# A change to a kernel

A Trainium2 kernel in raw Bass. Each change is traced through the code before it is run; then its result is given, and at the end why.

## The inputs

From the reference program:

~~~python
D_MODEL = 1024
BATCH = 1
SEQ = 256
DEPTH = 2
N_A_LAYERS = DEPTH // 2
N_B_LAYERS = DEPTH - N_A_LAYERS
CONV_WIDTH = 31
DIFF_HEADS = 8
DIFF_HEAD_DIM = 64
DIFF_V_DIM = 2 * DIFF_HEAD_DIM
ROT_DIM = DIFF_HEAD_DIM // 4
ROPE_THETA = 500000.0
Q_BLOCK = 128
MEM_TOKENS = 256
MEM_HEADS = 4
MEM_HEAD_DIM = D_MODEL // MEM_HEADS
FFN_HIDDEN = -(-(8 * D_MODEL) // (3 * 256)) * 256
RMS_EPS = 1e-6
LN_EPS = 1e-5
SUBLN_EPS = 1e-5
DEPTH_2 = 1
HEAD_DIM = 64
N_HEADS = D_MODEL // HEAD_DIM
NSA_HEADS = N_HEADS // 2
SWA_HEADS = N_HEADS - NSA_HEADS
NSA_KV = 2
NSA_GROUP = NSA_HEADS // NSA_KV
SWA_KV = 2
SWA_GROUP = SWA_HEADS // SWA_KV
MIX_WIDTH = (NSA_HEADS + SWA_HEADS) * HEAD_DIM
SWA_WINDOW = 128
NSA_WINDOW = 512
CMP_LEN = 32
CMP_STRIDE = 16
CMP_HIDDEN = 256
SLC_BLOCK = 64
SLC_TOPK = 16
NSA_BRANCHES = 3
BAND_QBLOCK = 128
SLC_QCHUNK = 64
D_FF = 2816
CONV_WIDTH_2 = 3
ROPE_THETA_2 = 10000.0
NEG = -1e30
BIG = 1e9
IN_WIDTH = int(sum(IN_SIZES))
def setup_inputs(seed=0):
    out = dict(first_inputs(seed))
    for name, value in second_inputs(seed + 1).items():
        if name != "x":
            out[name + "_2"] = value
    return out
def setup_inputs(seed=0):
    import zlib
    import numpy as np
    out = dict(_drawn_inputs(seed))
    spreads = {}
    factors = {'norm_mix': 3.047,
     'norm_mem': 8.0,
     'conv_b_pw1': 4.466,
     'conv_ln_b': 3.877,
     'kv_norm': 3.374,
     'diff_lambda_q1': 3.781,
     'diff_lambda_k1': 5.542,
     'diff_lambda_q2': 2.847,
     'diff_lambda_k2': 5.1,
     'diff_subln_g': 3.686,
     'swa_sinks_2': 4.062,
     'conv_b_2': 3.345}
    for name, (base, spread) in spreads.items():
        noise = np.random.default_rng([zlib.crc32(name.encode()), seed]).standard_normal(out[name].shape)
        drawn = base * np.exp(spread * noise) if base else spread * noise
        out[name] = __import__('jax').numpy.asarray(drawn.astype(out[name].dtype))
    for name, factor in factors.items():
        out[name] = (out[name] * factor).astype(out[name].dtype)
    return out
~~~

## The kernel

This version passes the check below. Parts that the changes do not touch are left out, as marked.

~~~python
import concourse.bass as bass
from concourse import mybir
from contextlib import ExitStack, contextmanager
import math
import numpy as np
F32 = mybir.dt.float32
F32R = mybir.dt.float32r
BF16 = mybir.dt.bfloat16
I32 = mybir.dt.int32
U32 = mybir.dt.uint32
ALU = mybir.AluOpType
ACT = mybir.ActivationFunctionType
AX_X = mybir.AxisListType.X
P = 128
D = 1024
S = 256
NT = S // P
DC = D // P
FF = 2816
FC = FF // P
KC = 8
MB = 256
# ... lines 23 to 43 left out
PLAN = [
    ("pw1", 8, 8), ("memk", 4, 4), ("memv", 8, 8), ("pw2", 4, 4),
    ("memq0", 4, 4), ("attn_mem0", 0, 4), ("memo0", 4, 4), ("gu0", 22, 22), ("down0", 12, 4),
    ("diffk", 4, 4), ("diffq", 4, 4), ("diffv", 4, 4), ("memk1", 4, 0), ("attn_diff", 0, 8), ("diffo", 4, 4),
# ... lines 48 to 51 left out
WHOLE = ("memk", "memv", "memk1")
T0, G0, L0 = {}, {}, {}
_t = _g = _l = 0
for _name, _nt, _ng in PLAN:
    T0[_name], G0[_name], L0[_name] = _t, _g, _l
# ... lines 57 to 60 left out
WHOLE_TILES = [T0[_n] + _k for _n in WHOLE for _k in range(NTILES[_n])]
WHOLE0, WHOLE1 = T0["memk"], T0["memv"] + NTILES["memv"]
SWA_KEYS, SWA_VALUES = T0["win"] + 6, T0["winv"]
WIDTHS = {SWA_KEYS: P, SWA_VALUES: P + 24}
def split_before(t):
    return t - sum(w < t for w in WHOLE_TILES)
CONSTS = [
    ("g_mix0", 8), ("g_mem0", 8), ("g_ffn0", 8), ("g_kv", 8), ("g_mix1", 8), ("g_mem1", 8), ("g_ffn1", 8),
    ("g_final", 8), ("b_pw1", 16), ("w_dw", DC * CONV), ("b_dw", 8), ("ln_g", 8), ("ln_b", 8), ("b_pw2", 8),
    ("g_sub", 1), ("lam", 256), ("g_pre2", 8), ("g_post2", 8), ("g_out2", 8), ("pe", 32), ("cmp_w2", 256),
# ... lines 71 to 81 left out
GAIN_ROWS = {"g_post2": NCONST, "g_fpost2": NCONST + D}
# ... lines 83 to 128 left out
def build(nc, weights, consts, x_in, mem_in, positions, out):
    ctx = ExitStack()
    with ctx:
        def sb(name, shape, dt=F32, where=ctx):
            return where.enter_context(nc.sbuf_tensor(name, shape, dt))
        def sem(name):
            return ctx.enter_context(nc.semaphore(name))
        raw = [sb(f"raw{j}", [P, KC, MB]) for j in range(2)]
# ... lines 137 to 142 left out
        held = [sb(f"held{j}", [P, KC, MB]) for j in range(2)]
# ... lines 144 to 146 left out
        MEM = sb("MEM", [P, DC, S])
        EW = sb("EW", [P, 2, 2, 2 * S])
        FH = sb("FH", [P, FC, S], F32R)
# ... lines 150 to 178 left out
        Ohi, Olo = FH[:, 0:8, :], FH[:, 8:16, :]
# ... lines 180 to 192 left out
        gain_rows = {"g_post2": MEM[:, 4:8, :], "g_fpost2": MEM[:, 0:4, :]}
# ... lines 194 to 196 left out
        acc = [ctx.enter_context(nc.psum_tensor(f"acc{j}", [P, 2, S], F32)) for j in range(2)]
# ... lines 198 to 201 left out
        turned_of = [PT, MEM[:, 0:4, :].rearrange("p (b a) s -> p b (a s)", b=2)]
        halves = lambda bank: bank.rearrange("p (a b) -> p a b", a=2)
        late_part = {2: halves(sc[:, 2, :]), 3: halves(sc[:, 3, :])}
        out_sums = [halves(sc[:, 0, :]), halves(sc[:, 1, :]), acc[0][:, :, :], acc[1][:, :, :]]
# ... lines 206 to 208 left out
        second_tp = acc[1][:, :, :].rearrange("p a b -> p (a b)")
        last_rows = [acc[1][:, 0, :], sc[:, 0, 0:S]]
        raw_loaded = [sem(f"raw_loaded{j}") for j in range(2)]
# ... lines 212 to 218 left out
        held_loaded = [sem(f"held_loaded{j}") for j in range(2)]
        hi_out, lo_dve = sem("hi_out"), sem("lo_dve")
        tile_done, acc_free = sem("tile_done"), sem("acc_free")
        s_given, s_taken, s_sq, s_h = sem("given"), sem("taken"), sem("sq_ready"), sem("h_ready")
        stat_ready, rt_ready, spread_ready, st_used = (sem(n) for n in ("stat_ready", "rt_ready", "spread_ready", "st_used"))
        gain_loaded, first_tap, late_free = sem("gain_loaded"), sem("first_tap"), sem("late_free")
# ... lines 225 to 233 left out
        rows_loaded, x_turned, h_turned = sem("rows_loaded"), sem("x_turned"), sem("h_turned")
        prod_ready, prod_used, conv_share = sem("prod_ready"), sem("prod_used"), sem("conv_share")
        dve_chain, act_chain, pool_chain = sem("dve_chain"), sem("act_chain"), sem("pool_chain")
        given = Steps(s_given, [("lam", 1), ("ln_sq", 4), ("ln", 4), ("rope", 1), ("gu0", 11), ("sub", 4), ("gu1", 11),
                                ("z", 2), ("post", 4), ("up2", 22)])
        taken = Steps(s_taken, [("x0", 4), ("lam", 1), ("pw1", 4), ("ln", 4), ("pw2", 4), ("rope", 1),
                                ("attn_mem0", 4), ("memo0", 4), ("gu0", 22), ("down0", 4), ("sub", 4), ("diffo", 4),
                                ("attn_mem1", 4), ("memo1", 4), ("gu1", 22), ("down1", 4), ("z0", 1), ("gates", 1), ("z1", 1),
                                ("outn", 8), ("post", 4), ("up2", 22)])
        sq = Steps(s_sq, [("mix0", 4), ("ln", 4), ("pw2", 4), ("memo0", 4), ("down0", 4), ("attn_diff", 8), ("diffo", 4),
                          ("memo1", 4), ("down1", 4), ("attn_nsa", 8), ("wout", 4), ("post", 4), ("down2", 5)])
        h = Steps(s_h, [("x0", 4), ("ln", 4), ("pw2", 4), ("attn_mem0", 4), ("memo0", 4), ("gu0", 11),
                        ("down0", 4), ("sub", 4), ("diffo", 4), ("attn_mem1", 4), ("memo1", 4), ("gu1", 11), ("down1", 4),
                        ("z", 2), ("outn", 8), ("post", 4), ("up2", 11)])
        NORMS = ["mix0", "ln_mu", "ln_var", "mem0", "ffn0", "attn1", "sub", "mem1", "ffn1", "final", "pre2", "out2"]
        N0 = {name: k for k, name in enumerate(NORMS)}
        RT = {"sub": 0, "out2": 1, "attn1": 2, "pre2": 3, "post2": 1, "fpre2": 0, "fpost2": 2}
        IN_COLUMNS = ["sub", "fpre2"]
        SQ_OF = {"mix0": "mix0", "ln_var": "ln", "mem0": "pw2", "ffn0": "memo0", "attn1": "down0", "mem1": "diffo", "ffn1": "memo1",
                 "final": "down1", "pre2": "down1"}
        joined = Steps(pairs_joined, [("mem0", 3), ("ffn0", 3), ("attn1", 3), ("mem1", 3), ("ffn1", 3), ("final", 2), ("pre2", 2 + 2)])
        JOINED_BEHIND = {"pw2": "mem0", "memo0": "ffn0", "down0": "attn1", "diffo": "mem1", "memo1": "ffn1", "down1": "final"}
# ... lines 256 to 259 left out
        def rot_chunks(name, k):
            return 1 if T0[name] + k == SWA_KEYS else 2
# ... lines 262 to 324 left out
        ATTN = {"attn_mem0": mem_units(0), "attn_diff": diff_units(), "attn_mem1": mem_units(1),
# ... lines 326 to 337 left out
        def tiles_done(name):
            return T0[name] + NTILES[name]
        block = ctx.enter_context(nc.Block())
        @block.sync
        def _(sp):
            cols = lambda ap: ap.rearrange("(c p) t -> p c t", p=P)
            gains = C0["b_pw1"][0]
            sp.dma_start(cst[:, 0:gains], consts[:, 0:gains]).then_inc(gain_loaded, 16)
            tile_of = lambda t: weights[t].rearrange("p (k m) -> p k m", k=KC)
            for p in range(4):
                k = slice(2 * p, 2 * p + 2)
                sp.dma_start(raw[0][:, k, :], tile_of(0)[:, k, :]).then_inc(head_loaded[p] if p < 3 else raw_loaded[0], 16)
            sp.dma_start(raw[1][:, :, :], tile_of(1)).then_inc(raw_loaded[1], 16)
            sp.dma_start(cst[:, gains:NCONST], consts[:, gains:NCONST]).then_inc(cst_loaded, 16)
            sp.dma_start(PT[:, 0, 0:S].bitcast(I32), positions.partition_broadcast(P)).then_inc(pos_loaded, 16)
            def load(i, j):
                t = tile_of(2 * i + j) if isinstance(i, int) else \
                    weights[bass.ds(2 * i + j, 1)].rearrange("o p (k m) -> p (o k) m", k=KC)
                sp.dma_start(raw[j][:, :, :], t).then_inc(raw_loaded[j], 16)
            def behind_split(first, end, done=1):
                with sp.Fori(first // 2 + done, end // 2 + 1) as i:
                    for j in range(2):
                        sp.wait_ge(lo_dve, 2 * i + (j - 1 - (first - split_before(first))))
                        load(i, j)
            def behind_whole(first, end):
                with sp.Fori(first // 2 + 1, end // 2 + 1) as i:
                    for j in range(2):
                        sp.wait_ge(tile_done, 2 * i + (j - 1))
                        load(i, j)
            late = T0["memk1"]
            for j in range(2):
                sp.wait_ge(lo_dve, 1 + j)
                load(1, j)
            sp.dma_start(MEM[:, :, :], cols(mem_in)).then_inc(mem_loaded, 16)
            behind_split(0, WHOLE0, 2)
            sp.wait_ge(tile_done, T0["pw1"] + 8)
            for j in range(2):
                sp.dma_start(held[j][:, :, :], tile_of(T0["memv"] + 6 + j)).then_inc(held_loaded[j], 16)
            behind_whole(WHOLE0, WHOLE1 - 4)
            for j in range(2):
                sp.wait_ge(tile_done, T0["memv"] + 4 + j + 1)
                sp.sem_inc(raw_loaded[j], 16)
                load(WHOLE1 // 2, j)
            behind_split(WHOLE1, late - 2)
# ... lines 382 to 388 stand in the diff
                    sp.wait_ge(x_final, 2 * tt + half + 1)
                    sp.dma_start(out[tt * P:(tt + 1) * P, half * 2 * S:(half + 1) * 2 * S].rearrange("p (a b) -> p a b", a=2),
                                 M2[:, 4 * tt + 2 * half:4 * tt + 2 * half + 2, :]).then_inc(out_done, 16)
            sp.wait_ge(out_done, 4 * 16)
        @block.gpsimd
        def _(pool):
            pc = Chain(pool, pool_chain)
            with pc.loop(DC + 2, 4, 2) as i:
                for b in range(2):
                    pool.wait_ge(prod_ready, 2 * i + (b - 3))
                    n = CONV_ACT[b] // 2
                    while n > 1:
                        lo, up = products[b][:, 0:n, :], products[b][:, n:2 * n, :]
                        pc.link(pool.tensor_tensor(out=lo, in0=lo, in1=up, op=ALU.add))
                        n //= 2
                    first, second = products[b][:, 0:1, :], products[b][:, 1:2, :]
                    if b == 0:
                        pool.tensor_tensor(out=batch_sum, in0=first, in1=second, op=ALU.add).then_inc(prod_used, 1)
                    else:
                        pc.link(pool.tensor_tensor(out=first, in0=first, in1=second, op=ALU.add))
                        pool.wait_ge(prod_used, i)
                        pool.wait_ge(conv_done, i - 1)
                        pool.tensor_tensor(out=pool_sum, in0=batch_sum, in1=first, op=ALU.add).then_inc(conv_share, 1)
                        pool.wait_ge(conv_share, i)
            pool.wait_ge(s_sq, sq.at("memo0"))
            pool.memset(E[:, :, :, :], 0.0).then_inc(turned_zero, 1)
        @block.tensor
        def _(pe):
            ident = C("ident")
            def three(dst, w, wl, x, xl, first, last):
                pe.matmul(dst, w, x, start=first, stop=False)
                pe.matmul(dst, w, xl, start=False, stop=False)
                return pe.matmul(dst, wl, x, start=False, stop=last)
            def tile_in(t):
                pe.wait_ge(lo_dve, t + 1)
# ... lines 424 to 435 stand in the diff
            def whole(j, name, i, per, k, turned=False, src=None, between=None):
                t = T0[name] + k
                if src is None:
                    pe.wait_ge(raw_loaded[j], 16 * (per // 2) * i + 16 * (t // 2 + 1))
                else:
                    pe.wait_ge(held_loaded[j], 16)
                src = raw[j] if src is None else src
                pe.wait_ge(acc_free, per * i + (G0[name] + k + 1))
                for m in range(2):
                    o = slice(m * P, (m + 1) * P)
                    if m and between:
                        between()
                    for c in range(KC):
                        w, x = src[:, c, :], MEM[:, c, :]
                        mm = pe.matmul(acc[j][:, m, :], x[:, o] if turned else w[:, o], w if turned else x,
                                       start=c == 0, stop=c == KC - 1)
                mm.then_inc(tile_done, 1)
            def columns(j, xhi, xlo, m, ks=range(KC), turned=False, first=True, last=True, to=None, width=MB):
                o = slice(m * P, (m + 1) * P)
                for k in ks:
                    w, wl, x, xl = whi[j][:, k, :], wlo[j][:, k, :], xhi[:, k, :], xlo[:, k, :]
                    a, z = first and k == ks[0], last and k == ks[-1]
                    dst = (acc[j] if to is None else to)[:, m, :]
                    if turned:
                        n = slice(0, width)
                        mm = three(dst[:, n], x[:, o], xl[:, o], w[:, n], wl[:, n], a, z)
# ... lines 462 to 468 stand in the diff
                    start = 1
                    if name != "pw1":
                        tile_in(L0[name])
                    if not norm_name:
                        pe.wait_ge(acc_free, G0[name] + 1)
                    if h.n[source] == 4:
                        for p in range(4):
                            if before_pair:
                                before_pair(p)
                            pe.wait_ge(s_h, h.at(source, p + 1))
                            if name == "pw1":
                                if p < 3:
                                    pe.wait_ge(lo_head, p + 1)
                                else:
                                    tile_in(L0[name])
                            for m in range(2):
                                mm = columns(0, xhi, xlo, m, range(2 * p, 2 * p + 2), first=p == m == 0, last=p == 3 and m == 1, to=to)
                    else:
                        pe.wait_ge(s_h, h.at(source))
                        for m in range(2):
                            mm = columns(0, xhi, xlo, m, to=to)
                    mm.then_inc(tile_done, 1)
                    def stats(of, src=SQ):
                        if of in joined.first:
                            pe.wait_ge(pairs_joined, joined.at("pre2", 3) if of == "final" else joined.at(of))
                        else:
                            pe.wait_ge(s_sq, sq.at(SQ_OF[of]))
                        norm_stats(of, src, chunks=2 if of in joined.first else DC)
                    if norm_name and norm_name != "fpre2":
# ... lines 498 to 503 stand in the diff
                        stats("pre2", SQF)
                    if norm_name == "fpre2":
                        spread("fpre2", [(tt, st[:, tt * P:(tt + 1) * P]) for tt in range(NT)])
                turns = NTILES[name] // 2 - (name == "win")
                spans = ((1, 2), (2, turns)) if norm_name else ((start, turns),)
                for begin, end in spans:
                  if begin == end:
                      continue
                  with loop(pe, end, begin) as i:
                    for j in range(2):
                        tile_in(2 * i + (L0[name] + j))
                        pe.wait_ge(acc_free, 2 * i + (G0[name] + j + (0 if norm_name and begin == 1 and j == 0 else 1)))
                        for m in range(2):
                            mm = columns(j, xhi, xlo, m, turned=turned)
                        mm.then_inc(tile_done, 1)
            def down(name, source, turned=False):
                def group(i, g, follow=False):
                    pe.wait_ge(acc_free, 2 * i + (G0[name] + g + 1))
                    for part in range(3):
                        j = (3 * g + part) % 2
                        ks = range(8 * part, min(8 * part + 8, FC))
                        tile_in(6 * i + (L0[name] + 3 * g + part))
                        for some in (ks[:4], ks[4:]):
                            if follow:
                                pe.wait_ge(s_h, h.at(source, some[-1] // 2 + 1))
                            for m in range(2):
                                for k in some:
                                    o = slice(m * P, (m + 1) * P)
                                    if turned:
                                        dst = last_rows[m] if i == g == 1 else acc[g][:, m, :]
                                        mm = three(dst, FH[:, k, o], FL[:, k, o], whi[j][:, k - 8 * part, :],
                                                   wlo[j][:, k - 8 * part, :],
                                                   k == 0 and (m == 0 or i == g == 1), k == FC - 1 and (m == 1 or i == g == 1))
                                        continue
                                    mm = three(acc[g][:, m, :], whi[j][:, k - 8 * part, o], wlo[j][:, k - 8 * part, o],
                                               FH[:, k, :], FL[:, k, :], m == k == 0, m == 1 and k == FC - 1)
                        mm.then_inc(tile_done, 1)
# ... lines 541 to 558 left out
            def group_stats(name, g):
                norm_name, columns_of = {"attn_diff": ("sub", lambda slot: slot), "attn_nsa": ("out2", lambda slot: slot // 4)}[name]
                slot = [u["slot"] for u in ATTN[name] if u["group"] == g][0] - (Q_SLOT if name == "attn_nsa" else 0)
                pe.wait_ge(s_sq, sq.at(name, g + 1))
                if g == 0:
                    pe.wait_ge(st_used, N0[norm_name])
# ... lines 565 to 600 left out
            def nsa_values(u, n):
                qt, c = u["qt"], u["c"]
                for b in range(2):
                    for kt in range(qt + 1):
                        for m in range(2):
                            r = slice(64 * m, 64 * m + 64)
                            pe.matmul(acc[0][r, 0, qt * P:(qt + 1) * P], V2[:, kt, b * P + 64 * m:][:, 0:64],
                                      turned_of[n % 2][:, b, m * S + kt * P:][:, 0:P], start=b == kt == 0, stop=False)
                for m in range(2):
                    r = slice(64 * m, 64 * m + 64)
                    mm = pe.matmul(acc[0][r, 0, qt * P:(qt + 1) * P], VCm[32 * c:32 * c + 32, 64 * m:64 * m + 64],
                                   CT[32 * c:32 * c + 32, (2 * qt + m) * P:(2 * qt + m + 1) * P], start=False, stop=True)
                return mm
            def attention(name, steps={}, between={}, between_step=None):
# ... lines 615 to 617 left out
                for s in range(len(units) + 3):
# ... lines 619 to 658 left out
                    if s >= 3 and units[s - 3]["kind"] != "cmp":
# ... lines 660 to 665 left out
                        for (rows, c0, w), v, (kn, p0, pw), first, last in u.get("PV", ()):
                            dst = acc[g % 2 if "mem" in name else 0][:, :, :].rearrange("p a b -> p (a b)")
# ... lines 668 to 671 left out
                    while summed < 8 and s >= ends[summed] + 7 and (name == "attn_diff" or s == 18):
# ... lines 673 to 682 left out
            stage("pw1", Hhi, Hlo, source="x0", norm_name="mix0")
# ... lines 684 to 687 left out
            def value_tile(k, between=None):
                whole(k % 2, "memv", 0, 8, k, turned=True, src=held[k % 2] if k >= 6 else None, between=between)
# ... lines 690 to 701 left out
            stage("pw2", Ohi, Olo, source="ln")
            pe.wait_ge(consts_ready, 1)
            for layer, before in ((0, "pw2"), (1, "diffo")):
                stage(f"memq{layer}", Hhi, Hlo, source=before, norm_name=f"mem{layer}")
                pe.wait_ge(acc_free, G0[f"attn_mem{layer}"] + 2)
                attention(f"attn_mem{layer}")
                stage(f"memo{layer}", Ohi, Olo, source=f"attn_mem{layer}")
                stage(f"gu{layer}", Hhi, Hlo, source=f"memo{layer}", norm_name=f"ffn{layer}")
                down(f"down{layer}", f"gu{layer}")
                if layer == 1:
                    break
                stage("diffk", Hhi, Hlo, source="down0", norm_name="attn1")
                stage("diffq", H2hi, H2lo)
                to_tokens("attn1")
                stage("diffv", Hhi, Hlo, turned=True)
                pe.wait_ge(acc_free, G0["attn_diff"] + 2)
                pe.wait_ge(rot_used, ROT0["win"])
# ... lines 719 to 730 stand in the diff
            columns(0, Hhi, Hlo, 0).then_inc(tile_done, 1)
            tile_in(L0["win"] + 7)
            pe.wait_ge(acc_free, G0["win"] + 8)
            for m in range(2):
                mm = columns(1, Hhi, Hlo, m)
            mm.then_inc(tile_done, 1)
            to_tokens("pre2")
            tile_in(L0["winv"])
            pe.wait_ge(acc_free, G0["winv"] + 1)
            for m in range(2):
                mm = columns(0, Hhi, Hlo, m, turned=True, width=WIDTHS[SWA_VALUES])
            mm.then_inc(tile_done, 1)
            def hidden_part(n):
                kv, j = n // 2, (T0["cmp"] + n) % 2
# ... lines 745 to 751 left out
                for k in range(KC):
                    z = [FHf[:, (2 * kv + l) * 480 + (8 * (n % 2) + k) * ROWS:][:, 0:ROWS] for l in range(2)]
                    mm = three(acc[1][0:ROWS, 0, :], z[0], z[1], whi[j][:, k, :], wlo[j][:, k, :],
                               n % 2 == k == 0, n % 2 == 1 and k == KC - 1)
                mm.then_inc(tile_done, 1)
            def sparse_values(m):
# ... lines 758 to 760 left out
                mm = columns(T0["wins"] % 2, Hhi, Hlo, m, turned=True, to=acc[1])
                if m:
                    mm.then_inc(tile_done, 1)
# ... lines 764 to 785 left out
            def heads_part(t, heads, dst, ms=range(2)):
                hi, lo = out_weights[t]
                tile_in(L0["wout"] + t)
                for k, c in enumerate(heads):
                    for m in ms:
                        o = slice(m * P, (m + 1) * P)
                        mm = three(dst[:, m - ms[0], :], Ohi[:, c, o], Olo[:, c, o], hi[:, c, :], lo[:, c, :],
# ... lines 793 to 807 left out
            def nsa_part(t):
# ... lines 809 to 816 left out
                heads_part(t, (0, 1, 2, 3), out_sums[t]).then_inc(tile_done, 1)
            attention("attn_nsa", {5: turn_hidden, 7: compressed, 8: lambda: pe.wait_ge(cmp_ready, 1),
# ... lines 819 to 849 left out
            meanwhile(14, acc[0][:, 0, 0:P])
            stage("up2", Hhi, Hlo, source="post", norm_name="fpre2", before_pair=sums_turned)
            down("down2", "up2", turned=True)
        @block.scalar
        def _(act):
            ac = Chain(act, act_chain)
            def split(load, j, done=None, between=None, width=MB):
                act.wait_ge(raw_loaded[j], load)
                if done is not None:
                    act.wait_ge(tile_done, done)
                act.activation(whi[j][:, 0:HALF, 0:width], raw[j][:, 0:HALF, 0:width], ACT.Copy).then_inc(hi_out, 1)
                if between:
                    between()
                act.activation(whi[j][:, HALF:KC, 0:width], raw[j][:, HALF:KC, 0:width], ACT.Copy).then_inc(hi_out, 1)
            def out_weight_half(t, half):
                tt = T0["wout"] + t
                k = slice(half * HALF, (half + 1) * HALF)
                if not half:
                    act.wait_ge(raw_loaded[t % 2], 16 * (tt // 2 + 1))
                    act.wait_ge(tile_done, T0["wins"] + 1)
                act.activation(out_weights[t][0][:, k, :], raw[t % 2][:, k, :], ACT.Copy).then_inc(hi_out, 1)
            def ahead(name, i, per, k, last=False, between=None):
                t = T0[name] + k
                if not last and not (isinstance(i, int) and per * i + t + 2 in WHOLE_TILES):
                    split(16 * (per // 2) * i + 16 * (t // 2 + 2), (T0[name] + k) % 2, per * i + (t + 1), between,
                          WIDTHS.get(t + 2, MB) if isinstance(i, int) and i == 0 else MB)
# ... lines 876 to 891 left out
            def last_down():
                for t in range(4):
# ... lines 894 to 896 left out
                    if t < 3:
                        act.wait_ge(rows_scaled, t + 1)
                        square_sums("fpost2", t, [acc[t % 2][:, tt, :] for tt in range(NT)])
# ... lines 900 to 902 left out
                    act.wait_ge(tile_done, T0["down2"] + 3 * t + 3)
# ... lines 904 to 943 left out
            def as_it_is(name, k):
                at, n = ROT_SLOT[name] + 2 * k, rot_chunks(name, k)
                act.wait_ge(tile_done, T0[name] + k + 1)
                src = first_acc if k == 0 and name != "diffq" else acc[k % 2][:, :, :]
# ... lines 948 to 958 left out
            def late_keys(k):
                act.wait_ge(tile_done, T0["memk1"] + k + 1)
                act.activation(pair(MKV, DC + 2 * k), acc[1][:, :, :], ACT.Copy).then_inc(late_free, 1)
# ... lines 962 to 995 left out
            def attention(name, steps={}):
# ... lines 997 to 1017 left out
                for s in range(len(units) + 5):
# ... lines 1019 to 1047 left out
                    if s >= 5 and units[s - 5]["last"]:
                        g = units[s - 5]["group"]
                        acc_out(name, g)
                        if "mem" in name:
                            act.activation(Ohi[:, 2 * g:2 * g + 2, :], A[:, 2 * g:2 * g + 2, :], ACT.Copy).then_inc(s_taken, 1)
                        else:
                            slot = units[s - 5]["slot"]
                            to = slot - (Q_SLOT if name == "attn_nsa" else 0)
                            if name == "attn_nsa":
                                act.activation(Ohi[:, to, :], A[:, slot, :], ACT.Copy, scale=C("g_out2", to, 1)).then_inc(s_taken, 1)
# ... lines 1058 to 1063 left out
            for p in range(4):
# ... lines 1065 to 1068 left out
                else:
                    act.wait_ge(raw_loaded[0], 16)
                act.activation(pair(whi[0], 2 * p), pair(raw[0], 2 * p), ACT.Copy).then_inc(hi_out if p % 2 else hi_head, 1)
            for p in range(4):
                act.activation(pair(SQ, 2 * p), pair(X, 2 * p), ACT.Square).then_inc(s_sq, 1)
            split(16, 1)
# ... lines 1075 to 1116 left out
            def key_tile(k):
                act.wait_ge(tile_done, T0["memk"] + k + 1)
                act.activation(pair(MKV, 2 * k), acc[k % 2][:, :, :], ACT.Copy).then_inc(acc_free, 1)
            def value_tile(k):
                act.wait_ge(tile_done, T0["memv"] + k + 1)
                act.activation(pair(MKV, 2 * DC + 2 * k), acc[k % 2][:, :, :], ACT.Copy).then_inc(acc_free, 1)
# ... lines 1123 to 1141 left out
            pw2 = 16 * (T0["pw2"] // 2 + 1)
# ... lines 1143 to 1146 left out
            split(pw2, 0)
            split(pw2, 1)
            value_tile(6)
            for p in range(4):
# ... lines 1151 to 1153 left out
                act.activation(Ohi[:, 2 * p:2 * p + 2, :], SQ[:, 2 * p:2 * p + 2, :], ACT.Copy).then_inc(s_taken, 1)
# ... lines 1155 to 1158 left out
            act.activation(rope_s[:, :], TG[:, 0, 0:S], ACT.Sin)
            act.activation(rope_c[:, :], TG[:, 1, 0:S], ACT.Sin).then_inc(s_taken, 1)
            def gain_row(name):
                at = GAIN_ROWS[name]
                act.dma_start(gain_rows[name], consts[:, at:at + D].rearrange("p (a b) -> p a b", a=4)).then_inc(rows_loaded, 16)
            for layer in range(2):
                plain(f"memq{layer}")
                attention(f"attn_mem{layer}")
                residual(f"memo{layer}", 2, [(Hhi, f"g_ffn{layer}")])
                ffn(f"gu{layer}", ACT.Silu)
                if layer == 1:
                    break
                residual("down0", 6, [(Hhi, "g_kv"), (H2hi, "g_mix1")])
# ... lines 1172 to 1187 stand in the diff
                act.wait_ge(s_given, given.at("z", kv + 1))
                act.activation(FHf[:, 2 * kv * 480:(2 * kv + 1) * 480], ZT, ACT.Copy).then_inc(s_taken, 1)
            plain("win")
            acc_out("winv", 0)
            act.activation(gates[:, :, :], V2[:, :, 3 * P:3 * P + 24], ACT.Sigmoid).then_inc(s_taken, 1)
            ahead("winv", 0, 1, 0)
            def hidden_act():
                act.wait_ge(mix_out, 2)
                for kv in range(2):
                    act.activation(SG[0:ROWS, kv, :], TG[0:ROWS, kv, 2:2 + S], ACT.Gelu_apprx_tanh).then_inc(hid_ready, 1)
                ahead("cmp", 0, 4, 3)
            def first_blocks_done():
                window_blocks(1)
# ... lines 1201 to 1207 left out
            attention("attn_nsa", {1: first_blocks_done, 2: lambda: ahead("cmp", 0, 4, 1), 3: lambda: ahead("cmp", 0, 4, 2),
# ... lines 1209 to 1211 left out
            up = 16 * (T0["up2"] // 2 + 1)
# ... lines 1213 to 1216 left out
            split(up, 0, T0["wout"] + 1)
            for t in range(4):
                acc_out("wout", t)
                square_sums("post2", t, [M2[:, 4 * tt + t, :] for tt in range(NT)])
                if t == 1:
                    split(up, 1, T0["wout"] + 2)
# ... lines 1223 to 1228 left out
            gain_row("g_fpost2")
# ... lines 1230 to 1232 left out
        def _(dve):
# ... lines 1234 to 1236 left out
            def lower(j, after, between=None, width=MB):
                n = slice(0, width)
                dve.wait_ge(hi_out, after + (-1))
                dve.tensor_tensor(out=wlo[j][:, 0:HALF, n], in0=raw[j][:, 0:HALF, n], in1=f(whi[j][:, 0:HALF, n]),
                                        op=ALU.subtract)
                if between:
                    between()
                dve.wait_ge(hi_out, after)
                dve.tensor_tensor(out=wlo[j][:, HALF:KC, n], in0=raw[j][:, HALF:KC, n], in1=f(whi[j][:, HALF:KC, n]),
                                  op=ALU.subtract).then_inc(lo_dve, 1)
            def out_weight_half(t, half):
                k = slice(half * HALF, (half + 1) * HALF)
                dve.wait_ge(hi_out, 2 * split_before(T0["wout"] + t) + half + 1)
                ins = dve.tensor_tensor(out=out_weights[t][1][:, k, :], in0=raw[t % 2][:, k, :], in1=f(out_weights[t][0][:, k, :]),
# ... lines 1251 to 1253 left out
            def ahead(name, i, per, k, last=False, between=None):
                t = T0[name] + k + 2
                if not last and not (isinstance(i, int) and per * i + t in WHOLE_TILES):
                    lower((T0[name] + k) % 2, 2 * per * i + 2 * (split_before(t) + 1), between,
                          width=WIDTHS.get(t, MB) if isinstance(i, int) and i == 0 else MB)
            def tile(name, i, per, k):
                dve.wait_ge(tile_done, per * i + (T0[name] + k + 1))
# ... lines 1261 to 1307 left out
            def gain_row(name, t):
                return gain_rows[name][:, t, :].unsqueeze(1).broadcast_to((P, NT, MB))
# ... lines 1310 to 1320 left out
            def last_down():
                dve.wait_ge(rows_loaded, 2 * 16)
                for t in range(4):
# ... lines 1324 to 1334 left out
                    dve.tensor_tensor(out=M2[:, t::4, :], in0=acc[t % 2][:, :, :], in1=gain_row("g_fpost2", t), op=ALU.mult)                        .then_inc(rows_scaled, 1)
# ... lines 1336 to 1338 left out
                    dve.sem_inc(acc_free, 1)
                    if t == 1:
                        ahead("down2", i, 6, ks[-1])
            def residual(name, per, outs):
                for start, stop in [(0, 2)]:
                    with loop(dve, stop, start) as i:
                        for g in range(2):
# ... lines 1346 to 1352 left out
                            if name == "pw2":
                                dve.scalar_tensor_tensor(out=pair(X, c)[:, 0, :], in0=acc[g][:, 0, :], scalar=col("b_pw2", c),
                                                         in1=pair(X, c)[:, 0, :], op0=ALU.add, op1=ALU.add)
                                dve.scalar_tensor_tensor(out=pair(X, c)[:, 1, :], in0=acc[g][:, 1, :], scalar=col("b_pw2", c + 1),
                                                         in1=pair(X, c)[:, 1, :], op0=ALU.add, op1=ALU.add).then_inc(acc_free, 1)
                            else:
                                dve.tensor_tensor(out=pair(X, c), in0=acc[g][:, :, :], in1=pair(X, c), op=ALU.add)\
# ... lines 1360 to 1383 left out
            def first_turn(eng_loop, norm_name):
                return ((0, 1), (1, eng_loop)) if norm_name and eng_loop > 1 else ((0, eng_loop),)
            def evacuate(name, i, j, ins, norm_name, more=None, between=False):
                tile(name, i, 2, j)
                if norm_name and j == 0 and isinstance(i, int) and i == 0:
                    ahead(name, i, 2, j)
                    norm(norm_name)
# ... lines 1391 to 1401 left out
            def times_r(dst, j, first=False):
                src = first_acc if first else acc[j][:, :, :]
# ... lines 1404 to 1418 left out
            def project(name, dst, norm_name=None):
                turns = first_turn(NTILES[name] // 2, norm_name)
                for start, stop in turns:
                    links = 0 if start or not norm_name else NORM_LINKS
                    with ch.loop(stop, links, start) as i:
                        for j in range(2):
                            evacuate(name, i, j, times_r(pair(dst, 4 * i + 2 * j), j, norm_name and not start and j == 0), norm_name)
# ... lines 1426 to 1428 left out
            def ffn(name, norm_name):
                up = TU[:, :, 2:2 + S]
                for start, stop in first_turn(11, norm_name):
                    with loop(dve, stop, start) as i:
                        evacuate(name, i, 0, times_r(TG[:, :, 2:2 + S], 0, not start), norm_name)
# ... lines 1434 to 1437 left out
                        evacuate(name, i, 1, times_r(up, 1), norm_name)
# ... lines 1439 to 1455 left out
            def conv_ffn(name, norm_name):
                up = E[:, 1, :, :]
                for start, stop in first_turn(11, norm_name):
                    with ch.loop(stop, 3 + 4 + (0 if start else SUM_LINKS), start) as i:
# ... lines 1460 to 1465 left out
                        if not start:
                            sum_columns(norm_name, "post", rt[:, RT[norm_name], 0:NT]).then_inc(rt_ready, 1)
                            tile(name, 0, 2, 0)
                            ahead(name, 0, 2, 0)
                            dve.wait_ge(spread_ready, IN_COLUMNS.index(norm_name) + 1)
# ... lines 1471 to 1477 left out
                        else:
                            evacuate(name, i, 0, times_r(TG[:, :, 2:2 + S], 0), norm_name, gate_conv, between=True)
                        if start:
# ... lines 1481 to 1483 left out
                            evacuate(name, i, 1, times_r(TU[:, :, 2:2 + S], 1), norm_name, up_conv, between=True)
# ... lines 1485 to 1516 left out
            def attention(name, steps={}):
                units, u0 = ATTN[name], U0[name]
                def copy_out(s):
                    if 4 <= s < len(units) + 4 and units[s - 4]["last"]:
                        n, g = u0 + s - 4, units[s - 4]["group"]
                        a = acc[(G0[name] + g) % 2 if "mem" in name else 0]
# ... lines 1523 to 1527 left out
                def out_rest(s):
                    if name == "attn_nsa" and 6 <= s and units[s - 6]["last"]:
# ... lines 1530 to 1532 left out
                        dve.scalar_tensor_tensor(out=Olo[:, to, :], in0=A[:, slot, :], scalar=C("g_out2", to, 1),
                                                 in1=f(Ohi[:, to, :]), op0=ALU.mult, op1=ALU.subtract).then_inc(s_h, 1)
                for s in range(len(units) + 6):
# ... lines 1536 to 1597 left out
                    if "mem" in name and s >= 6:
                        g = units[s - 6]["group"]
                        dve.wait_ge(s_taken, taken.at(name, g + 1))
                        dve.tensor_tensor(out=Olo[:, 2 * g:2 * g + 2, :], in0=A[:, 2 * g:2 * g + 2, :],
                                          in1=f(Ohi[:, 2 * g:2 * g + 2, :]), op=ALU.subtract).then_inc(s_h, 1)
# ... lines 1603 to 1607 left out
            dve.sem_inc(conv_done, 1)
            dve.sem_inc(prod_used, 1)
            dve.sem_inc(conv_share, 1)
            dve.sem_inc(acc_free, 2)
            for p in range(4):
# ... lines 1613 to 1618 left out
                dve.tensor_tensor(out=pair(wlo[0], 2 * p), in0=pair(raw[0], 2 * p), in1=f(pair(whi[0], 2 * p)), op=ALU.subtract)\
                    .then_inc(lo_head if p < 3 else lo_dve, 1)
            lower(1, 4)
# ... lines 1622 to 1651 left out
            def pw1_tile(t):
                tile("pw1", 0, 8, t)
                dst, src = (TU, acc[1]) if t % 2 else (TG, acc[0] if t else first_acc)
# ... lines 1655 to 1710 left out
            dve.sem_inc(st_used, 1)
# ... lines 1712 to 1720 left out
            def ln_rest(p):
                dve.wait_ge(s_taken, taken.at("ln", p + 1))
                dve.tensor_tensor(out=Olo[:, 2 * p:2 * p + 2, :], in0=SQ[:, 2 * p:2 * p + 2, :],
                                  in1=f(Ohi[:, 2 * p:2 * p + 2, :]), op=ALU.subtract).then_inc(s_h, 1)
# ... lines 1725 to 1734 left out
            for k, part in enumerate(TWO_PI):
                link(dve.scalar_tensor_tensor(out=r0, in0=turn, scalar=-part, in1=ang if k == 0 else r0,
# ... lines 1737 to 1745 left out
            def values(name, dst, norm_name):
                to_tokens(norm_name)
                for start, stop in ((0, 1), (1, 2)):
                    with loop(dve, stop, start) as i:
                        for j in range(2):
                            tile(name, i, 2, j)
                            for tt in range(NT):
                                ins = dve.tensor_scalar(dst(i, j, tt), acc[j][:, tt, :], rt[:, RT[norm_name], tt:tt + 1], None, op0=ALU.mult)
# ... lines 1754 to 1757 left out
            for layer in range(2):
                project(f"memq{layer}", A, f"mem{layer}")
                dve.wait_ge(acc_free, G0[f"attn_mem{layer}"] + 2)
                attention(f"attn_mem{layer}")
                residual(f"memo{layer}", 2, [(Hhi, Hlo, f"g_ffn{layer}")])
                ffn(f"gu{layer}", f"ffn{layer}")
                if layer == 1:
                    break
                residual("down0", 6, [(Hhi, Hlo, "g_kv"), (H2hi, H2lo, "g_mix1")])
                ahead("diffk", 0, 4, 0)
                norm("attn1")
                tables("diffk")
                ahead("diffk", 0, 4, 1)
                rotate("diffk", 0)
                rotate("diffk", 1)
                projected("diffk", 2)
                projected("diffk", 3)
                for k in range(4):
# ... lines 1776 to 1795 stand in the diff
            norm("pre2", [lambda: ahead("win", 0, 8, 1), lambda: ahead("win", 0, 8, 2)])
            ahead("win", 0, 8, 3)
            tables("win")
            rotate("win", 0)
            rotate("win", 1)
            for k in range(2, 5):
                ahead("win", 0, 8, k + 2)
                rotate("win", k)
            rotate("win", 5)
            def window_blocks(kv):
                if kv:
                    dve.wait_ge(s_h, h.at("z", kv))
                    dve.wait_ge(acc_free, G0["win"] + 8 + 2)
# ... lines 1809 to 1835 left out
            out_acc(dve.tensor_tensor(out=A[:, VC_SLOT:VC_SLOT + 2, :], in0=acc[1][:, :, :], in1=both(R[:, :]), op=ALU.mult))
# ... lines 1837 to 1840 left out
            out_acc(values_out(1, acc[0]))
# ... lines 1842 to 1847 left out
            def hidden_out(kv):
                tile("cmp", 0, 4, 2 * kv + 1)
                dve.tensor_copy(TG[0:ROWS, kv, 2:2 + S], acc[1][0:ROWS, 0, :]).then_inc(mix_out, 1)
                ahead("cmp", 0, 4, kv + 1)
            def step7():
                tile("wins", 0, 1, 0)
                values_out(0, acc[1]).then_inc(mix_out, 1)
# ... lines 1855 to 1876 left out
            attention("attn_nsa", {1: step1, 2: step2, 3: lambda: hidden_out(0), 4: lambda: hidden_out(1),
# ... lines 1878 to 1882 left out
            first, second, quotient, second2 = (factors[:, 2 * k:2 * k + 2] for k in range(4))
            link(inverse_root("out2", 4, D // 2, RMS_EPS, factors[:, 0:4]))
            link(dve.reciprocal(quotient, second))
            link(dve.tensor_tensor(out=quotient, in0=first, in1=quotient, op=ALU.mult))
            link(dve.tensor_tensor(out=second2, in0=second, in1=second, op=ALU.mult))
            dve.wait_ge(rows_loaded, 16)
            def lower_half(j, half, n):
                k = slice(half * HALF, (half + 1) * HALF)
                dve.wait_ge(hi_out, 2 * (split_before(T0["up2"]) + n) + half + 1)
                ins = dve.tensor_tensor(out=wlo[j][:, k, :], in0=raw[j][:, k, :], in1=f(whi[j][:, k, :]), op=ALU.subtract)
                if half:
                    ins.then_inc(lo_dve, 1)
            for t in range(4):
                tile("wout", 0, 4, t)
                dve.wait_ge(part_taken, 2 * t + 2 if t < 2 else t + 3)
                for tt in range(NT):
                    part = M2[:, 4 * tt + t, :]
                    ins = dve.scalar_tensor_tensor(out=part, in0=out_sums[t][:, tt, :], scalar=quotient[:, tt:tt + 1],
                                                   in1=part, op0=ALU.mult, op1=ALU.add)
                ins.then_inc(acc_free, 1)
                dve.wait_ge(acc_free, G0["wout"] + t + 3)
                dve.tensor_tensor(out=MG[:, t::4, :], in0=M2[:, t::4, :], in1=gain_row("g_post2", t), op=ALU.mult)
# ... lines 1905 to 1911 left out
            link(dve.tensor_tensor(out=root, in0=root, in1=second, op=ALU.mult))
# ... lines 1913 to 1944 left out
def column_tile(w, cols, k0=0):
    part = w[k0:k0 + KC * P][:, cols]
    tile = np.zeros((KC * P, MB), w.dtype)
    tile[:part.shape[0], :part.shape[1]] = part
    return tile.reshape(KC, P, MB).transpose(1, 0, 2).reshape(P, KC * MB)
def weight_tiles(w):
# ... lines 1951 to 1985 left out
    turned = lambda a, n=P: in_heads(TURNED2, a, n)
    tiles.append(column_tile(win, turned(k_c, 64) * 2 + turned(k_c + 64, 64) * 2))
    for q in (q_n, q_w):
        order = [c for hd in pairs for c in turned(q + 64 * hd, 64)]
        tiles.append(column_tile(win, order[0:MB]))
        tiles.append(column_tile(win, order[MB:]))
    tiles.append(column_tile(win, turned(k_s) + turned(k_w)))
    tiles.append(column_tile(win, turned(k_sw)))
# ... lines 1994 to 2006 left out
def packed_constants(w, rows):
# ... lines 2008 to 2015 left out
    parts = {
# ... lines 2017 to 2024 left out
        "g_pre2": vec(w["attn_pre_norm_2"][0]), "g_post2": vec(w["attn_post_norm_2"][0]),
# ... lines 2026 to 2071 left out
~~~

## The check

Each version is built for the chip and then run in the instruction-level simulator with its race detector on. The run must end, and the outputs must be finite and agree with the reference within bounds. A version can fail by a data race, a semaphore race, a deadlock, NaN or inf, wrong values, a read of memory that it has not written, or a refusal by the build. The simulator fills memory that was never written with NaN and refuses most reads of bytes that still belong to an earlier tile.

## Change 1, to the kernel above

~~~diff
--- before.py
+++ after.py
@@ -382,7 +382,13 @@
             sp.wait_ge(tile_done, T0["diffq"] + 4)
             sp.dma_start(MEM[:, :, :], cols(mem_in)).then_inc(mem_loaded, 16)
             behind_split(late - 2, late)
-            behind_whole(late, late + 4)
+            sp.wait_ge(tile_done, T0["diffv"] + 4)
+            for j in range(2):
+                sp.dma_start(held[j][:, :, :], tile_of(late + 2 + j)).then_inc(held_loaded[j], 16)
+            for j in range(2):
+                sp.wait_ge(tile_done, late + j + 1)
+                sp.sem_inc(raw_loaded[j], 16)
+                load(late // 2 + 2, j)
             behind_split(late + 4, TILES - 2)
             for tt in range(NT):
                 for half in range(2):
@@ -424,12 +430,15 @@
             def late_keys(k, part):
                 if part == 0:
                     pe.wait_ge(mem_loaded, 2 * 16)
-                    pe.wait_ge(raw_loaded[k % 2], 16 * ((T0["memk1"] + k) // 2 + 1))
+                    if k < 2:
+                        pe.wait_ge(raw_loaded[k], 16 * (T0["memk1"] // 2 + 1))
+                    else:
+                        pe.wait_ge(held_loaded[k % 2], 2 * 16)
                     if k:
                         pe.wait_ge(late_free, k)
-                m = part // 2
+                m, src = part // 2, (raw if k < 2 else held)[k % 2]
                 for c in range(4 * (part % 2), 4 * (part % 2) + 4):
-                    mm = pe.matmul(acc[1][:, m, :], raw[k % 2][:, c, m * P:(m + 1) * P], MEM[:, c, :],
+                    mm = pe.matmul(acc[1][:, m, :], src[:, c, m * P:(m + 1) * P], MEM[:, c, :],
                                    start=c == 0, stop=c == KC - 1)
                 if part == 3:
                     mm.then_inc(tile_done, 1)
@@ -462,7 +471,7 @@
                     else:
                         mm = three(dst, w[:, o], wl[:, o], x, xl, a, z)
                 return mm
-            def stage(name, xhi, xlo, turned=False, source=None, norm_name=None, before_pair=None):
+            def stage(name, xhi, xlo, turned=False, source=None, norm_name=None, before_pair=None, second=None):
                 start = 0
                 to = first_acc if norm_name else None
                 if source is not None:
@@ -498,6 +507,8 @@
                         stats("final" if norm_name == "pre2" else norm_name)
                     tile_in(L0[name] + 1)
                     pe.wait_ge(acc_free, G0[name] + 2)
+                    if second:
+                        second()
                     columns(1, xhi, xlo, 0)
                     columns(1, xhi, xlo, 1).then_inc(tile_done, 1)
                     if norm_name == "pre2":
@@ -719,12 +730,13 @@
                 attention("attn_diff", between={0: (0, 0), 1: (0, 1), 2: (0, 2), 3: (0, 3), 5: (1, 0), 7: (1, 1), 9: (1, 2), 11: (1, 3),
                                                 13: (2, 0), 15: (2, 1), 17: (2, 2), 18: (2, 3)},
                           between_step=late_keys)
-                for part in range(4):
+                for part in range(2):
                     late_keys(3, part)
-                pe.wait_ge(late_free, 4)
                 spread("sub", [(2 * hd + tt, sc[:, hd // 2, (hd % 2) * S + tt * P:][:, 0:P])
                                for hd in range(DIFF_HEADS) for tt in range(NT)])
-                stage("diffo", Ohi, Olo, source="sub")
+                for part in range(2, 4):
+                    late_keys(3, part)
+                stage("diffo", Ohi, Olo, source="sub", second=lambda: pe.wait_ge(late_free, 4))
             stage("win", Hhi, Hlo, source="down1", norm_name="pre2")
             tile_in(L0["win"] + 6)
             pe.wait_ge(acc_free, G0["win"] + 7)
@@ -1172,16 +1184,16 @@
                 plain("diffk")
                 plain("diffq")
                 plain("diffv")
-                attention("attn_diff", {5: lambda: late_keys(0), 12: lambda: late_keys(1)})
+                out_load = 16 * (T0["diffo"] // 2 + 1)
+                attention("attn_diff", {5: lambda: late_keys(0), 9: lambda: split(out_load, 0, T0["diffv"] + 4),
+                                        12: lambda: late_keys(1), 16: lambda: split(out_load, 1, T0["diffv"] + 4)})
                 late_keys(2)
-                ahead("memk1", 0, 4, 2)
-                late_keys(3)
-                gain_row("g_post2")
                 for p in range(4):
                     act.wait_ge(s_given, given.at("sub", p + 1))
                     act.activation(Ohi[:, 2 * p:2 * p + 2, :], A[:, 2 * p:2 * p + 2, :], ACT.Copy,
                                    scale=gsub[:, 0:1]).then_inc(s_taken, 1)
-                ahead("memk1", 0, 4, 3)
+                late_keys(3)
+                gain_row("g_post2")
                 residual("diffo", 2, [(Hhi, "g_mem1")])
             residual("down1", 6, [(Hhi, "g_both")])
             def window_blocks(kv):
@@ -1776,20 +1788,24 @@
                     projected("diffq", k)
                 dve.wait_ge(acc_free, G0["diffv"] + 2)
                 values("diffv", lambda i, j, tt: slot(MKV, 4 * i + (2 * DC + 2 * j + tt)), "attn1")
-                attention("attn_diff")
+                out_halves = 2 * (split_before(T0["diffo"]) + 1)
+                attention("attn_diff", {10: lambda: lower(0, out_halves), 17: lambda: lower(1, out_halves + 2)})
                 norm_columns("sub", 16, P, SUBLN_EPS)
-                ahead("memk1", 0, 4, 2)
                 dve.wait_ge(spread_ready, IN_COLUMNS.index("sub") + 1)
                 dve.wait_ge(acc_free, G0["attn_diff"] + 8 + 2)
-                for p in range(4):
+                def scaled(p):
                     q = A[:, 2 * p:2 * p + 2, :]
                     dve.tensor_tensor(out=q, in0=sc[:, p, :].rearrange("p (a b) -> p a b", a=2), in1=q, op=ALU.mult).then_inc(s_given, 1)
-                for p in range(4):
+                def scaled_rest(p):
                     dve.wait_ge(s_taken, taken.at("sub", p + 1))
                     q = slice(2 * p, 2 * p + 2)
                     dve.scalar_tensor_tensor(out=Olo[:, q, :], in0=A[:, q, :], scalar=gsub[:, 0:1], in1=f(Ohi[:, q, :]),
                                              op0=ALU.mult, op1=ALU.subtract).then_inc(s_h, 1)
-                ahead("memk1", 0, 4, 3)
+                scaled(0)
+                for p in range(3):
+                    scaled(p + 1)
+                    scaled_rest(p)
+                scaled_rest(3)
                 residual("diffo", 2, [(Hhi, Hlo, "g_mem1")])
             residual("down1", 6, [(Hhi, Hlo, "g_both")])
             ahead("win", 0, 8, 0)
~~~

### Trace

1. The diff in its order.
- sp: tiles `late+2`, `late+3` go to `held[j]` (`held_loaded`); `raw_loaded[j]` gets a plain `sem_inc` of 16, then tiles of `load(late // 2 + 2, j)` go to `raw[j]`.
- PE `late_keys`: source `raw` for k<2, `held` for k≥2, with changed waits; the output stays `acc[1]`.
- PE `stage`: new parameter `second`, called before `columns(1, ...)`.
- PE after `attn_diff`: two parts of key 3, `spread`, two parts, then `diffo`; the `late_free` wait of 4 moves into `second`.
- ACT: splits of the first two `diffo` tiles move to attention steps 9 and 16; `late_keys(3)` and `gain_row` move behind the Ohi copies.
- DVE: `lower` calls move to steps 10 and 17; `scaled` and `scaled_rest` interleave.

2. Numbering from PLAN: pw1 0-7, memk 8-11, memv 12-19, pw2 20, memq0 24, memo0 28, gu0 32-53, down0 54-65, diffk 66, diffq 70, diffv 74-77, memk1 78-81, diffo 82-85. G0 of attn_diff is 74 and of diffo 82. Whole tiles below 78 number 12, below 82 number 16.

3. Do the loads still count right? `behind_split(76, 78)` runs i=39 and loads tiles 78 and 79, waiting for `lo_dve` 65 and 66, leaving `raw_loaded[j]` at 16*40=640. The old `behind_whole(78, 82)` loaded 80 to 83. Now 80 and 81 go to `held`, `sem_inc` makes 656, and `load(41, j)` loads 82 and 83 for 672. `out_load = 16 * (82 // 2 + 1)` is 672. Tile 84 follows with `lo_dve >= 84-1-16 = 67`, which is the lower half of tile 82. The counts agree.

4. Can the plain increment meet another wait on `raw_loaded`? PE waits for 640 at key 0 on semaphore 0, and at key 1 on semaphore 1. The increment on 0 stands behind `tile_done` 79, so key 0 is past its wait; that on 1 stands behind 80. The next waiter asks for 672, needing both the increment and the full DMA count. No wait asks for 656. The full-count rule of the Trainium skill's DMA page is kept.

5. Overwriting `raw[0]` with tile 82: its reader was key 0, finished at `tile_done` 79. Likewise `raw[1]` at 80. Tiles 80 and 81 are no longer in `raw`, and `late_keys` takes `held` for them.

6. `held`: previous readers were memv tiles 6 and 7, long before `tile_done` 78. `held_loaded` goes 16 to 32; PE passed its wait for 16 before `tile_done` 20, so the second DMA is ordered behind it. Key 2 waits 32 on semaphore 0, key 3 on semaphore 1. Any view laid over `held` sits on lines left out and stays undecided. The wait on `T0["diffv"] + 4` puts the load behind the diffk, diffq and diffv projections.

7. Splitting earlier: `split(out_load, 0, 78)` writes `whi[0]`. Its last reader is tile 76, and tile 77 for `whi[1]`; both are done at 78. `late_keys` uses `raw` and `held` only, never `whi`. DVE writes `wlo` behind `hi_out`, which inherits the wait.
`hi_out` stood at 2*66=132 after tile 77. `out_halves` is 2*(66+1)=134, so `lower(0, 134)` waits 133 and 134, and `lower(1, 136)` waits 135 and 136. `lo_dve` becomes 67 and 68, what `tile_in` of diffo and the sp waits want.

8. Could these waits close a cycle? `s == 18` as PE's last step gives 16 units. ACT step 9 needs load 82, which needs key 0 from PE step 3. ACT step 16 needs load 83, which needs key 1 from PE step 11. Key 1 starts at PE step 5 with `late_free` 1, given at ACT step 5. Key 2 starts at PE step 13 with `late_free` 2, given at ACT step 12, itself behind PE step 11. sp is not held by later work: its held loads wait for 78, then 79, then 80. DVE step 10 waits on ACT step 9, and DVE 17 on ACT 16. For a cycle, ACT would have to need a later DVE step; the exact per-step waits are left out, but the printed offsets have ACT handling `units[s - 5]` and DVE `units[s - 4]` at a step, so in the copy-out of a finished group ACT needs only an earlier DVE step; that its other waits need no later one is likely, not shown.

9. After attention: key 3 parts 0 and 1 need `late_free` 3. ACT runs `late_keys(2)` directly after attention, waiting `tile_done` 81, set by PE step 18. Then PE reaches `spread`, which overwrites `sc`. Did the old wait of 4 protect `sc` from ACT's score reads? The wait for 3 also follows all of ACT's attention, since ACT is in order and `late_keys(2)` stands after it. DVE's part is covered by the statistics that `spread` needs, issued after DVE's attention.

10. Interrupting key 3 by `spread`: part 1 ends m=0 at c=7; part 2 starts m=1 with `start=c == 0`. By the PSUM page of the Trainium skill the start clears bits, not data, in the bank, so the finished m=0 half stays. No open group of `acc[1]` is cut by it, and `spread` is given `sc` targets.

11. Does diffo overwrite `acc[1]` before ACT copies key 3? Tile 82 goes to `acc[0]`. Tile 83 goes to `acc[1]` behind `second()`, `late_free` 4. The call stands within `if source is not None`, which diffo enters, and before the first `columns(1, ...)`; the remaining loop span is (1, 2). It also orders attn_mem1's later MKV reads on PE.

12. The new ACT order: Ohi copies wait `s_given`, then `late_keys(3)` waits `tile_done` 82. PE gives 82 after `spread` without waiting for `s_h`. ACT's Ohi copies need DVE's `scaled`, which needs `spread_ready` and `acc_free` 84, neither behind `late_free` 4. No cycle appears. `gain_row("g_post2")` overwrites MEM 4:8 after ACT waited 82, so all key reads of MEM are over.

13. DVE interleave: scaled 0, scaled 1, rest 0, scaled 2, rest 1, scaled 3, rest 2, rest 3. ACT needs given 1 before taken 1, satisfied at each place. `scaled_rest(p)` reads A written by the same engine; the DRAIN alone would not make that safe, but `s_taken` p+1 implies ACT saw `s_given` for that pair, so completion is transitively established. The `s_given` and `s_h` order by p is unchanged.

14. Operands stay legal: matmul weights from `held` are F32 like `raw`, in SBUF, and `whole` already takes them so. No buffer is added.

15. Weighing: no fault on printed lines. The riskiest new access is diffo's second tile writing `acc[1]` while ACT still copies key 3, closed by `second=lambda: pe.wait_ge(late_free, 4)`. What stays open is a hidden view over `held` or `whi` during `attn_diff`. The forecast is that the version passes.

Verdict before the run: it passes the check (chance of passing: 80 in 100).

### Result

The version passed the check. It also gave the right result on a Trainium2 chip.

## Why change 1 passed

A near version failed with a data race:

~~~text
RaceCondition: Single-core race (core 0)
READ(MEM) without proper synchronization with prior op WRITE(MEM) that updates rows_loaded to 16, but this READ only waited on rows_loaded >= 0. The prior op is SDMA packets on HWDGE queue of Activation (qActDynamicHW) engines 0,1,2,3,4,5,6,7,8,9,10,11,12,13,14,15 (#20 on engine 0).
Prior Instruction I-7779 : ACT DMACopy out=[dt.float32@MEM_set+1024:[[2048, 128], [1, 1024]]] in=[dt.float32@consts_set+2060:[[4108, 128], [1, 1024]]] queue=qActDynamicHW mode=Copy oob_is_err=True cce_op=AluOpType.bypass single_packet=False ant_dge_precooked=True  update:S[rows_loaded]+=16
[cut]
~~~

From that version to this one:

~~~diff
--- before.py
+++ after.py
@@ -1189,5 +1189,4 @@
                                         12: lambda: late_keys(1), 16: lambda: split(out_load, 1, T0["diffv"] + 4)})
                 late_keys(2)
-                gain_row("g_post2")
                 for p in range(4):
                     act.wait_ge(s_given, given.at("sub", p + 1))
@@ -1195,4 +1194,5 @@
                                    scale=gsub[:, 0:1]).then_inc(s_taken, 1)
                 late_keys(3)
+                gain_row("g_post2")
                 residual("diffo", 2, [(Hhi, "g_mem1")])
             residual("down1", 6, [(Hhi, "g_both")])
~~~

The easiest place to break is the gain-row DMA. `gain_rows` puts `g_post2` on `MEM[:, 4:8, :]`, and every part pair of a PE key tile reads `MEM[:, c, :]` for all eight chunks. The change moves half of key 3 behind `spread`, so these reads end later, at `tile_done` 82.

On ACT, `late_keys(3)` begins with `act.wait_ge(tile_done, T0["memk1"] + k + 1)`, which is 78+3+1 = 82. With `gain_row("g_post2")` placed after it, the DMA is issued only when the last key matmul is complete.

The near version issued `gain_row` right after `late_keys(2)`, which waits only for 81. The message shows an ACT DMA write to MEM at offset 1024, 1024 elements per partition (chunks 4 to 7), racing with a READ(MEM) that waited on `rows_loaded >= 0`. The reader is not named; likely it is a PE matmul of key 3. The two versions differ only in the place of that call.

The deciding rule comes from code and message: a DMA that overwrites a buffer read by another engine must be issued behind a wait that covers its last reader. The next write to `acc[1]` is guarded separately, by `second=lambda: pe.wait_ge(late_free, 4)`.

The trace in hindsight. The forecast was right. Step 12 decided it: the wait for 82 ends all key reads before `gain_row`. Step 15 ranked another access as riskiest, but its closing line is also correct.

Step 8 is false in "its held loads wait for 78, then 79, then 80": both held loads wait for 78 only; 79 and 80 gate the `sem_inc` and `load` of tiles 82 and 83. Its conclusion stands.

The recounted values 640, 656, 672, 133 to 136, `lo_dve` 67 and 68, and `acc_free` 84 agree. Steps 8 and 9 rest partly on left-out attention and `spread` lines; step 6 left a view over `held` open. The passing run settles those doubts for the simulator, and the chip run gave the right result.

To carry over. When matmuls that read a buffer are moved later, find each DMA that reuses those bytes and compute whether the last wait before its issue covers the last moved matmul, as 82 does here and 81 does not.
